# A change to a kernel

A Trainium2 kernel in raw Bass. Each change is traced through the code before it is run; then its result is given, and at the end why.

## The inputs

From the reference program:

~~~python
D_MODEL = 2048
BATCH = 1
SEQ = 256
DEPTH = 1
BRANCH_W = D_MODEL // 2
N_BRANCH = 3
RW_HEAD = 64
RW_HEADS = BRANCH_W // RW_HEAD
RW_DECAY_RANK = 64
RW_AAA_RANK = 64
RW_LN_EPS = 64e-5
RW_COLS = 4 * BRANCH_W + RW_DECAY_RANK + RW_AAA_RANK
SSD_HEAD = 64
SSD_HEADS = BRANCH_W // SSD_HEAD
SSD_GROUPS = 4
SSD_STATE = 128
SSD_CONV = 4
SSD_CHUNK = 128
SSD_XBC = BRANCH_W + 2 * SSD_GROUPS * SSD_STATE
SSD_COLS = BRANCH_W + SSD_XBC + SSD_HEADS
SSD_NORM_EPS = 1e-5
SC_CONV = 3
SC_COLS = 4 * BRANCH_W
GATE_COLS = N_BRANCH * D_MODEL
IN_COLS = RW_COLS + SSD_COLS + SC_COLS + GATE_COLS
NORM_EPS = 1e-6
kernel_name = "hybrid_rwkv7_mamba2_shortconv_gated_merge"
_drawn_inputs = setup_inputs
def setup_inputs(seed: int = 0) -> dict:
    key = jax.random.key(seed)
    ks = jax.random.split(key, 24)
    f32 = jnp.float32
    nrm = lambda k, shape, s: jax.random.normal(k, shape, f32) * s
    dt0 = jnp.exp(jax.random.uniform(ks[14], (DEPTH, SSD_HEADS), f32) * (np.log(0.1) - np.log(0.001)) + np.log(0.001))
    return {
        'x': nrm(ks[0], (BATCH, SEQ, D_MODEL), 1.0),
        'norm_w': 1.0 + nrm(ks[1], (DEPTH, D_MODEL), 0.05),
        'w_in': nrm(ks[2], (DEPTH, D_MODEL, IN_COLS), D_MODEL ** -0.5),
        'rw_mu': jax.random.uniform(ks[3], (DEPTH, RW_COLS), f32),
        'rw_w0': jax.random.uniform(ks[4], (DEPTH, BRANCH_W), f32, -6.0, 1.0),
        'rw_w2': nrm(ks[5], (DEPTH, RW_DECAY_RANK, BRANCH_W), 0.5 * RW_DECAY_RANK ** -0.5),
        'rw_a0': nrm(ks[6], (DEPTH, BRANCH_W), 0.5),
        'rw_a2': nrm(ks[7], (DEPTH, RW_AAA_RANK, BRANCH_W), 0.5 * RW_AAA_RANK ** -0.5),
        'rw_kk': 0.85 + nrm(ks[8], (DEPTH, BRANCH_W), 0.05),
        'rw_ka': 1.0 + nrm(ks[9], (DEPTH, BRANCH_W), 0.05),
        'rw_rk': nrm(ks[10], (DEPTH, RW_HEADS, RW_HEAD), 0.1),
        'rw_ln_w': 1.0 + nrm(ks[11], (DEPTH, BRANCH_W), 0.05),
        'rw_ln_b': nrm(ks[12], (DEPTH, BRANCH_W), 0.01),
        'ssd_conv_w': nrm(ks[13], (DEPTH, SSD_CONV, SSD_XBC), SSD_CONV ** -0.5),
        'ssd_conv_b': nrm(ks[15], (DEPTH, SSD_XBC), 0.01),
        'ssd_dt_bias': dt0 + jnp.log(-jnp.expm1(-dt0)),
        'ssd_a_log': jnp.log(jax.random.uniform(ks[16], (DEPTH, SSD_HEADS), f32, 1.0, 16.0)),
        'ssd_d': 1.0 + nrm(ks[17], (DEPTH, SSD_HEADS), 0.1),
        'ssd_norm_w': 1.0 + nrm(ks[18], (DEPTH, BRANCH_W), 0.05),
        'sc_conv_w': nrm(ks[19], (DEPTH, SC_CONV, BRANCH_W), SC_CONV ** -0.5),
        'w_branch': nrm(ks[20], (DEPTH, N_BRANCH, BRANCH_W, D_MODEL), BRANCH_W ** -0.5),
        'w_out': nrm(ks[21], (DEPTH, D_MODEL, D_MODEL), D_MODEL ** -0.5),
        'final_norm_w': 1.0 + nrm(ks[22], (D_MODEL,), 0.05),
    }
def setup_inputs(seed=0):
    import zlib
    import numpy as np
    out = dict(_drawn_inputs(seed))
    spreads = {}
    factors = {'rw_w2': 8.0,
     'rw_kk': 28.144,
     'rw_ka': 4.437,
     'rw_ln_w': 5.436,
     'rw_ln_b': 41.175,
     'ssd_conv_b': 8.0,
     'ssd_d': 2.846,
     'ssd_norm_w': 3.939}
    for name, (base, spread) in spreads.items():
        noise = np.random.default_rng([zlib.crc32(name.encode()), seed]).standard_normal(out[name].shape)
        drawn = base * np.exp(spread * noise) if base else spread * noise
        out[name] = __import__('jax').numpy.asarray(drawn.astype(out[name].dtype))
    for name, factor in factors.items():
        out[name] = (out[name] * factor).astype(out[name].dtype)
    return out
~~~

## The kernel

This version passes the check below. Parts that the changes do not touch are left out, as marked.

~~~python
from contextlib import ExitStack
import numpy as np
import concourse.bass as bass
from concourse import mybir
F32 = mybir.dt.float32
F32R = mybir.dt.float32r
ALU = mybir.AluOpType
ACT = mybir.ActivationFunctionType
AX = mybir.AxisListType
P = 128
D = 2048
T = 256
W = 1024
KT = D // P
CT = W // P
NG, NS = 4, 128
RW0 = 0
RANKS = 4 * W
SSD0 = RANKS + 128
DT0 = SSD0 + 2 * W + 2 * NG * NS
SC0 = DT0 + 16
GATE0 = SC0 + 4 * W
EXP_M_HALF = float(np.exp(-0.5))
RING = 4
KC = 4
CW = 256
OW = 512
OUT_BANK = (2, 0, 2, 0)
X_BANK = (4, 5, 6, 7, 0, 1)
BLK = 16
CL = 64
NC = T // CL
CPB = P // CL
MU, W0, A0, KK, KA, RK, LNW, LNB, NW, SNW = 0, 33, 41, 49, 57, 65, 73, 81, 89, 105
ROWS0 = 113
CVW, CVB, SCW = 128, 192, 208
ROWS1 = 104
PRE_STRIPS = 7
PRE = PRE_STRIPS * 4
ITER = 20
LAST = 12
MAIN_END = PRE + 7 * ITER + LAST
GATES = 12
GATE_Q = 8
GATE_END = MAIN_END + 3 * 4 * GATES
CHUNKS = GATE_END + 8 * 4
PRE_TILES = 2 * PRE_STRIPS
ITER_TILES = 10
LAST_TILES = 6
MAIN_TILES = PRE_TILES + 7 * ITER_TILES + LAST_TILES
SLOTS = 2 * ITER
AHEAD = 2
ORDER = (1, 0, 2, 3)
V_P1 = 18
V_ST = V_P1 + 6
V_XT = V_ST + 1
V_VAR = V_ST + NC
def build_program(nc, x, norm_w, w_in, rw_mu, rw_w0, rw_w2, rw_a0, rw_a2, rw_kk, rw_ka, rw_rk, rw_ln_w, rw_ln_b,
# ... lines 59 to 61 left out
    with ctx:
        def sb(name, shape, dt=F32):
            return ctx.enter_context(nc.sbuf_tensor(name, shape, dt))
        def sem(name):
            return ctx.enter_context(nc.semaphore(name))
# ... lines 67 to 84 left out
        def lot(a, n=1):
            return lots[:, a, :] if n == 1 else lots[:, a:a + n, :]
        def flat(a, n):
            return lots[:, a:a + n, :].rearrange("p a t -> p (a t)")
# ... lines 89 to 96 left out
        ksq, nrm, rin, bon = (lot(n) for n in range(13, 17))
# ... lines 98 to 110 left out
        yc, ysq = lot(29), lot(12)
# ... lines 112 to 144 left out
        head1 = sb("head1", [P, P])
# ... lines 146 to 149 left out
        eps3 = sb("eps3", [P, 4])
# ... lines 151 to 170 left out
        acs_d = nc.dram_tensor("acs_rows", (CT, 2 * T), F32, kind="Internal").ap()
        ps = ctx.enter_context(nc.psum_tensor("ps", [P, 8, 512], F32))
        A, B, C, E = (ps[:, n, :] for n in range(4, 8))
        def side(n):
            return slice(64 * n, 64 * n + 64)
        def quad(n):
            return slice(32 * n, 32 * n + 32)
        def block_at(copy, i, *function):
            return copy(t64[quad(i), :, 32 * (i % 2):32 * (i % 2) + 32].rearrange("p (e b) n -> p e b n", e=2),
                        ps[quad(i), 4:6, 0:64].rearrange("p e (b n) -> p e b n", b=2), *function)
        BANKS = (0, 2, 0, 0, 2)
# ... lines 182 to 208 left out
        def _(sp):
# ... lines 210 to 215 left out
            def slot_free(c):
                sp.wait_ge(lo_done, c - (RING - 1))
            def strip(c, cols, widths=(P, P), first=False, quarters=range(4)):
                for q in quarters:
                    if not first:
                        slot_free(c + q)
                    for at, c0, w in ((0, cols[0], widths[0]), (P, cols[1], widths[1])):
                        src = w_in[0, q * KC * P:(q + 1) * KC * P, bass.ds(c0, w)].rearrange("(k p) c -> p k c", p=P)
                        sp.dma_start(raw[:, q, :, at:at + w], src).then_inc(raw_in[q], 16)
            def block_chunk(c, slot, src):
                slot_free(c)
                for k in (1, 0):
                    sp.dma_start(raw_o[:, slot, k, :], src(k)).then_inc(raw_in[slot], 16)
            def load_lora(j):
                sp.dma_start(lorat[0:64, 0, :], rw_w2[0, :, bass.ds(j * P, P)]).then_inc(lora_in, 16)
                sp.dma_start(lorat[64:128, 1, :], rw_a2[0, :, bass.ds(j * P, P)]).then_inc(lora_in, 16)
# ... lines 232 to 241 left out
            def load_acs(j):
                sp.dma_start(acb[:].rearrange("p e t -> p (e t)"), acs_d[bass.ds(j, 1), :].broadcast_to([P, 2 * T])
                             ).then_inc(s["acb_in"], 16)
            def main(j, last):
                c = PRE + j * ITER
                strip(c, (SSD0 + W + j * P, SSD0 + j * P))
# ... lines 248 to 275 left out
                        def src(k):
                            if y < GATE_Q:
                                return w_in[0, (2 * y + k) * P:(2 * y + k + 1) * P, bass.ds(i * OW + (GATE0 + br * D), OW)]
                            kt = 2 * (y - GATE_Q) + k
                            return w_branch[0, br, kt * P:(kt + 1) * P, bass.ds(i * OW, OW)]
# ... lines 281 to 289 left out
            def store(b, lo, hi):
                sp.dma_start(out[0, b * P:(b + 1) * P, lo:hi], z[:, b, lo:hi]).then_inc(s["stored"], 16)
# ... lines 292 to 305 left out
        def _(pool):
            gp = nc.gpsimd
            for t, v in ((ident[:], 0.0), (mask4, 1.0), (m16s, 1.0), (m16b, 1.0), (head1[:], 1.0),
# ... lines 309 to 311 left out
                gp.memset(t, v)
            gp.memset(eps3[:, 2:3], 1e-5).then_inc(s["const_z"], 1)
            pool.wait_ge(s["const_z"], 1)
            gp.affine_select(out=ident[:], in_=ident[:], compare_op=ALU.not_equal, fill=1.0, base=0,
# ... lines 316 to 337 left out
            def kk_unit(j):
                pool.wait_ge(s["kk_ok"], j + 1)
                pool.wait_ge(s["kk_rin"], j + 1)
                gp.tensor_tensor(kh, kk, krin, ALU.mult).then_inc(s["kh_ok"], 1)
            def main(j, last):
                pool.wait_ge(s["kh_ok"], j + 1)
                pool.wait_ge(s["sig_wa"], j + 1)
                gp.tensor_tensor(bv, kh, sga[:, 1, :], ALU.mult).then_inc(s["bv_ok"], 1)
                pool.wait_ge(tile_out, j * ITER_TILES + PRE_TILES + 6)
                gp.tensor_tensor(scx[:, 2:2 + T], scb[:, 1, :], scb[:, 2, :], ALU.mult).then_inc(s["sc_cx"], 1)
                if not last:
                    kk_unit(j + 1)
# ... lines 350 to 357 left out
            for j in range(CT):
                last = gp.tensor_tensor(sqs[:, j, :], o[:, 1, j, :], o[:, 1, j, :], ALU.mult)
            last.then_inc(s["sq_ok"], 1)
        @block.scalar
        def _(act):
# ... lines 363 to 370 left out
            act.wait_ge(s["x_sq"], 1)
            sc.activation(rowst[:, 2:3], rowst[:, 0:1], ACT.Sqrt, scale=1.0 / D, bias=eps3[:, 0:1]).then_inc(s["x_rt"], 1)
            for h in range(2):
                act.wait_ge(first_x_in[1 + h], 16)
# ... lines 375 to 380 left out
            act.wait_ge(s["x_sq"], 4)
            sc.activation(rowst[:, 3:4], rowst[:, 8:9], ACT.Sqrt, scale=1.0 / D, bias=rowst[:, 9:10]).then_inc(s["x_rt"], 1)
            def split_hi(c, slot, use, width=CW, first=False):
                act.wait_ge(raw_in[slot], use * 32)
                if not first:
                    act.wait_ge(chunk_used, c - (RING - 1))
                sc.activation(whi[:, slot, :, 0:width], raw[:, slot, :, 0:width], ACT.Copy).then_inc(hi_done, 1)
# ... lines 388 to 392 left out
            def low(strip, t, bank, dst):
                if t == 0:
                    act.wait_ge(tile_done, strip + 1)
                else:
                    act.wait_ge(chunk_used, strip * 4 + 4)
                sc.activation(dst, ps[:, bank + t, T:2 * T], ACT.Copy).then_inc(low_out, 1)
            def first_tap(ch, src, dst):
                sc.activation(dst, src[:, 0:T], ACT.Identity, scale=prm[:, bass.ds(ch + CVW, 1)],
                              bias=prm[:, bass.ds(ch + CVB, 1)]).then_inc(s["tap_ok"], 1)
            def low_shift(a, t, bank, strip):
                low(strip, t, bank, pq[:, ORDER[2 * a + t], 1:1 + T])
            def kept(j, w):
                act.wait_ge(tile_out, PRE_TILES + j * ITER_TILES - 3 + ORDER[w])
                sc.activation(qq[:, w, :], pq[:, w, 1:1 + T], ACT.Copy, scale=omm[:, bass.ds(j + w * CT, 1)]
                              ).then_inc(s["qq_ok"], 1)
            for k in range(KT):
                act.wait_ge(s["x_tr"], k + 1)
                sc.activation(hhi[:, k, :], ps[:, X_BANK[k % 6], 0:T], ACT.Copy,
                              scale=prm[:, NW + k:NW + k + 1]).then_inc(s["h_hi"], 1)
                if k in (3, 7, 11):
                    split_hi(1 + k // 4, 1 + k // 4, 1, P + 16, first=True)
            act.wait_ge(s["prm_d"], 1)
            def kk_scale(j):
                act.wait_ge(s["shifted"], j * 4 + 1)
                sc.activation(ksq, sh[:, 1, :], ACT.Square, scale=prm[:, bass.ds(j + KK, 1)]).then_inc(s["kk_sq"], 1)
                sc.activation(kk, sh[:, 1, :], ACT.Copy, scale=prm[:, bass.ds(j + KK, 1)]).then_inc(s["kk_ok"], 1)
            def kk_root(j):
                act.wait_ge(s["kk_max"], j + 1)
                sc.activation(knrm, ksq, ACT.Sqrt).then_inc(s["kk_rt"], 1)
            def half_logits(j):
                act.wait_ge(s["lora_mm"], j + 1)
                sc.activation(tanhs[:, 0, :], A[:, 0:T], ACT.Tanh, scale=0.5, bias=halfb[:, bass.ds(j, 1)])
                sc.activation(tanhs[:, 1, :], C[:, 0:T], ACT.Tanh, scale=0.5,
                              bias=halfb[:, bass.ds(j + CT, 1)]).then_inc(s["tanh_wa"], 1)
                act.wait_ge(s["tanh_wa"], j + 1)
                sc.activation(sga, tanhs, ACT.Identity, scale=0.5, bias=eps3[:, 3:4]).then_inc(s["sig_wa"], 1)
            for c in range(PRE):
                n = c + AHEAD
# ... lines 431 to 445 left out
                if c == 4:
# ... lines 447 to 449 left out
                    act.wait_ge(dtp_in, 32)
                    sc.activation(dts[:, 0, :], ps[0:16, 3, T:2 * T], ACT.Identity, bias=dtc[:, 0:1]).then_inc(low_out, 1)
                    act.wait_ge(tile_out, 1)
                    sc.activation(qq[:, 0, :], pq[:, 0, 1:1 + T], ACT.Copy, scale=omm[:, 32:33]).then_inc(s["qq_ok"], 1)
                if c % 4 == 0 and 8 <= c <= 20:
                    for t in range(2):
# ... lines 456 to 465 left out
                    for t in range(2):
                        m = 2 * (c // 4 - 2) + t
                        act.wait_ge(s["bc_s"], 3 * m + 3)
                        sc.activation((cvt, cvt2)[t], (cv, cv2)[t], ACT.Tanh, scale=0.5).then_inc(s["bc_th"], 1)
                if c == 24:
                    for t in range(2):
# ... lines 472 to 474 left out
                if c == 23:
# ... lines 476 to 478 left out
                    act.wait_ge(s["dt_v"], 1)
                    sc.activation(dts[:, 2, :], dts[:, 1, :], ACT.Exp, scale=-1.0).then_inc(s["dt_e"], 1)
                    sc.activation(dtc[:, 2:3], dtc[:, 1:2], ACT.Exp).then_inc(s["dt_ae"], 1)
                    act.wait_ge(s["dt_v"], 2)
# ... lines 483 to 486 left out
            def gate_split(n, i, y):
                base = MAIN_END + n * 4 * GATES
                split_hi(base + i * GATES + y, (base + y) % RING, (base + y) // RING + 1 + i * (GATES // RING))
            def sigmoids(n, i, first=False):
                if first:
                    act.wait_ge(tile_out, MAIN_TILES)
                for b in range(2):
                    g = 8 * n + i * 2 + b
                    if b == 0:
                        act.wait_ge(tile_done, i + (4 * n + MAIN_TILES // 2 + 1))
                    else:
                        act.wait_ge(chunk_used, i * GATES + (MAIN_END + n * 4 * GATES + GATE_Q))
                    if not first:
                        act.wait_ge(s["gy_ok"], g - 1)
                    sc.activation(sgt[:, b, :], ps[:, 2 + b, :], ACT.Sigmoid).then_inc(tile_out, 1)
            def main(j, last):
# ... lines 503 to 506 left out
                def split(c):
                    split_hi(base + c, c % RING, PRE // RING + j * (ITER // RING) + c // RING + 1)
                for t in range(2 * (LAST + GATES) if last else SLOTS):
# ... lines 510 to 521 left out
                    if t == 0:
                        act.wait_ge(s["cum"], j + 1)
                        sc.activation(steps[:, :, 1:], ls.rearrange("p (c t) -> p c t", c=NC), ACT.Exp, scale=-EXP_M_HALF)
                        sc.activation(gg, ls, ACT.Exp, scale=EXP_M_HALF).then_inc(s["exps"], 1)
                        for half in range(2):
                            low_shift(1, half, BANKS[4], strip0 - 1)
# ... lines 528 to 531 left out
                    if t == 26:
                        act.wait_ge(s["bon_ok"], j + 1)
                        sc.activation(bon, bon, ACT.Identity, bias=prm[:, bass.ds(j + LNB, 1)]).then_inc(s["bon_b"], 1)
                        act.wait_ge(s["shifted"], j * 4 + 4)
                        sc.activation(s2g, sh[:, 3, :], ACT.Tanh, scale=0.5).then_inc(s["halved"], 1)
                    if t == 5:
                        act.wait_ge(s["tr_vk"], j + 1)
# ... lines 539 to 541 left out
                        def by_head(src):
                            return src.rearrange("p e (b n) -> p e b n", b=2)
# ... lines 544 to 549 left out
                    if t == 17:
                        act.wait_ge(tile_out, nt + 2)
                        sc.activation(zp[:, 1, :], zp[:, 0, :], ACT.Tanh, scale=0.5).then_inc(s["halved"], 1)
                    if t == 10:
                        act.wait_ge(s["acb_in"], j * 16 + 16)
# ... lines 555 to 560 left out
                        act.wait_ge(s["seg_ok"], j + 1)
                        sc.activation(seg, seg, ACT.Exp, scale=-1.0).then_inc(s["seg_e"], 1)
                    if t == V_XT + 1:
                        act.wait_ge(s["x_tr2"], j + 1)
                        sc.activation(xst.rearrange("p b n -> p (b n)"), E[:, 0:T], ACT.Copy,
                                      scale=0.5).then_inc(s["xst_ok"], 1)
                    if t == 16:
                        low(strip0 + 1, 0, BANKS[1], scb[:, 0, :])
# ... lines 569 to 587 left out
                        act.wait_ge(s["h_mm"], j + 1)
                        for i in (0, 2):
                            op = sc.activation(t64[quad(i), :, 32:64], A[quad(i), 0:P].rearrange("p (q n) -> p q n", q=4), ACT.Copy)
                        op.then_inc(s["h_ok"], 1)
                    if t == V_P1 + 4:
                        act.wait_ge(s["x_s"], j * 3 + 3)
                        sc.activation(cvt, cv, ACT.Tanh, scale=0.5).then_inc(s["halved"], 1)
                    if t == V_P1 + 4:
                        act.wait_ge(s["uw_mm"], j + 1)
                        sc.activation(uw.rearrange("p (e b) n -> p e (b n)", e=2), ps[:, 4:6, 0:T], ACT.Copy).then_inc(s["uw_ok"], 1)
                    if t == 23:
                        low(strip0 + 2, 0, BANKS[2], scb[:, 2, :])
                        low(strip0 + 2, 1, BANKS[2], scb[:, 3, :])
                    if t == V_P1 + 5:
                        act.wait_ge(s["yz_mm"], j + 1)
                        sc.activation(yz.rearrange("p q (c n) -> p c q n", c=CPB),
                                      ps[:, 4:6, 0:T].rearrange("p c (q n) -> p c q n", q=4), ACT.Copy).then_inc(s["yz_ok"], 1)
                    if t == 24:
                        act.wait_ge(tile_out, nt + 6)
                        sc.activation(scc, scb[:, 3, :], ACT.Tanh, scale=0.5).then_inc(s["halved"], 1)
                        if t // 2 < nchunks:
                            split(t // 2 + AHEAD)
                    if t == 28:
                        act.wait_ge(s["sc_f"], j + 1)
                        sc.activation(ohi[:, bass.ds(j, 1), :], scf.unsqueeze(1), ACT.Copy).then_inc(s["oc_hi"], 1)
                    if t == V_ST + NC - 1:
                        act.wait_ge(s["y_mm"], j + 1)
                        for e in range(2):
                            h = slice(64 * e, 64 * e + 64)
                            op = sc.activation(yc[h, :].rearrange("p (c n) -> p c n", c=NC),
                                               B[h, :].rearrange("p (c x) -> p c x", c=NC)[:, :, h], ACT.Copy)
                        op.then_inc(s["yc_ok"], 1)
                        act.wait_ge(s["yc_ok"], j + 1)
                        sc.activation(ysq, yc, ACT.Square).then_inc(s["ysq_ok"], 1)
                    if t == V_VAR + 1:
                        act.wait_ge(s["var_mm"], j + 1)
                        sc.activation(nrm, C[:, 0:T], ACT.Sqrt, scale=1.0 / 64, bias=eps3[:, 1:2]).then_inc(s["var_rt"], 1)
                    if t == 31 and not last:
                        low_shift(0, 0, BANKS[3], strip0 + 3)
                        kept(j + 1, 1)
                    if t == 32 and not last:
                        kk_scale(j + 1)
                        low_shift(0, 1, BANKS[3], strip0 + 3)
                    if t == 33 and not last:
                        kept(j + 1, 0)
                    if t == 35 and not last:
                        kk_root(j + 1)
                        half_logits(j + 1)
            with act.Fori(0, CT - 1) as j:
                main(j, False)
            main(CT - 1, True)
            def split_merged(i):
                act.wait_ge(s["mt"], i + 1)
                src = ps[:, 4 + 2 * (i % 2):6 + 2 * (i % 2), :].rearrange("p a (k t) -> p (a k) t", k=2)
                sc.activation(hhi[:, 4 * i:4 * i + 4, :], src, ACT.Copy).then_inc(s["m_hi"], 1)
            for n in range(3):
                if n > 0:
                    base = MAIN_END + n * 4 * GATES
                    act.wait_ge(s["gn_ok"] if n == 1 else s["oa_ok"], CT)
                    act.wait_ge(chunk_used, base)
                    for half in range(2):
                        r = slice(4 * half, 4 * half + 4)
                        sc.activation(ohi[:, r, :], o[:, 2 - n, r, :], ACT.Copy).then_inc(s["osp_hi"], 1)
                def gates(i, tail=False, group_norm=False):
                    for y in range(GATES):
                        gate_split(n, i, y + AHEAD)
                        if y == GATE_Q:
                            sigmoids(n, i)
                        if tail and y in (9, 10):
                            act.wait_ge(chunk_used, GATE_END - GATES + GATE_Q)
                            split_merged(y - 9)
                        if group_norm and y == 6:
                            for g in range(4):
                                act.wait_ge(s["gn_mm"], g + 1)
                                sc.activation(sqs[:, g, :], ps[:, 4 + g, 0:T], ACT.Sqrt, scale=1.0 / 256,
                                              bias=eps3[:, 2:3]).then_inc(s["gn_rt"], 1)
                if n == 0:
                    gates(1, group_norm=True)
# ... lines 666 to 670 left out
            def outs(i, tail):
                for y in range(AHEAD + 1, 8 if tail else 8 + AHEAD + 1):
                    if i == 0 and y == 5:
                        split_merged(3)
                    split_hi(GATE_END + i * 8 + y, y % RING, GATE_END // RING + 1 + i * 2 + y // RING)
                for b in range(1 if tail else 2):
                    act.wait_ge(s["out_ok"], i * 2 + (b + 1))
                    sc.activation(sqd[:, b, :], xtok[:, b, bass.ds(i * OW, OW)], ACT.Square,
                                  accum_out=rowst[:, bass.ds(i + (8 + 4 * b), 1)]).then_inc(s["f_sq"], 1)
            for i in range(3):
                outs(i, False)
            sc.activation(rowst[:, 6:7], eps3[:, 0:1], ACT.Sqrt)
            outs(3, True)
            def row_root(b):
                act.wait_ge(s["f_sum"], b + 1)
                sc.activation(rowst[:, 2 + b:3 + b], rowst[:, b:b + 1], ACT.Sqrt, scale=1.0 / D, bias=eps3[:, 0:1]
                              ).then_inc(s["f_act"], 1)
                act.wait_ge(s["f_rs"], b + 1)
            row_root(0)
            act.wait_ge(s["z_ok"], 7)
            sc.activation(z[:, 0, 1024:D], z[:, 0, 1024:D], ACT.Copy, scale=rowst[:, 4:5]).then_inc(s["f_hi"], 1)
            act.wait_ge(s["out_ok"], 8)
            sc.activation(sqd[:, 1, :], xtok[:, 1, 3 * OW:4 * OW], ACT.Square, accum_out=rowst[:, 15:16]).then_inc(s["f_sq"], 1)
            row_root(1)
            act.wait_ge(s["z_ok"], 8)
            for q in (2, 3):
                part = z[:, 1, q * OW:(q + 1) * OW]
                sc.activation(part, part, ACT.Copy, scale=rowst[:, 5:6]).then_inc(s["f_hi"], 1)
            act.wait_ge(s["f_hi"], 3)
            act.dma_start(out[0, P:2 * P, 3 * OW:D], z[:, 1, 3 * OW:D]).then_inc(s["stored"], 16)
        @block.vector
        def _(dve):
# ... lines 703 to 705 left out
            def token_scale(b):
                dve.wait_ge(s["x_rt"], b + 1)
                v.reciprocal(rowst[:, 4 + b:5 + b], rowst[:, 2 + b:3 + b]).then_inc(s["x_rs"], 1)
                dve.wait_ge(s["x_rs"], b + 1)
                ts(rdiag[:, b, :], ident[:], rowst[:, 4 + b:5 + b], None, ALU.mult).then_inc(s["x_n"], 1)
# ... lines 711 to 727 left out
            def split_lo(c, slot, width=CW):
                dve.wait_ge(hi_done, c + 1)
                tt(wlo[:, slot, :, 0:width], raw[:, slot, :, 0:width], whi[:, slot, :, 0:width].bitcast(F32),
                   ALU.subtract).then_inc(lo_done, 1)
            def fold(n, bank, dst, rows=P, half=None):
                dve.wait_ge(low_out, n + 1)
                tt(dst, ps[0:rows, bank, 0:T], dst if half is None else half, ALU.add).then_inc(tile_out, 1)
            def fold_shift(j, w, bank):
                fold(PRE_TILES + j * ITER_TILES - 4 + ORDER[w], bank, pq[:, w, 1:1 + T])
            def conv(done, at, ch, src, dst):
                for k in range(1, 4):
                    if k > 1:
                        dve.wait_ge(done, at + k - 1)
                    stt(dst, src[:, k:k + T], prm[:, bass.ds(ch + (CVW + 16 * k), 1)], dst, ALU.mult, ALU.add).then_inc(done, 1)
# ... lines 742 to 752 left out
            def shift(j, w):
                dve.wait_ge(s["qq_ok"], j * 4 + 2 + ORDER[w])
                stt(sh[:, w, :], pq[:, w, 0:T], prm[:, bass.ds(j + (MU + w * CT), 1)], qq[:, w, :], ALU.mult, ALU.add
                    ).then_inc(s["shifted"], 1)
            def kk_floor(j):
                dve.wait_ge(s["kk_mm"], j + 1)
                ts(ksq, B[:, 0:T], 1e-24, None, ALU.max).then_inc(s["kk_max"], 1)
            def kk_recip(j):
                dve.wait_ge(s["kk_rt"], j + 1)
                v.reciprocal(krin, knrm).then_inc(s["kk_rin"], 1)
            def decays(j):
                dve.wait_ge(s["sig_wa"], j + 1)
                v.tensor_tensor_scan(ls, restart[:], sga[:, 0, :], 0.0, ALU.mult, ALU.add).then_inc(s["cum"], 1)
# ... lines 766 to 827 left out
            def gate_split(n, i, y):
                base = MAIN_END + n * 4 * GATES
                split_lo(base + i * GATES + y, (base + y) % RING)
            def gated(n, i):
                for b in range(2):
# ... lines 833 to 841 left out
                    else:
                        tt(gy[:, b, :], sgt[:, b, :], ps[:, b, :], ALU.mult).then_inc(s["gy_ok"], 1)
                        dve.wait_ge(s["gy_ok"], g + 1)
                        tt(m, m, gy[:, b, :], ALU.add).then_inc(s["mg_ok"], 1)
            def main(j, last):
                base = PRE + j * ITER
                nt = PRE_TILES + j * ITER_TILES
                nchunks = LAST if last else ITER
                def col(at):
                    return prm[:, bass.ds(j + at, 1)]
                def scores():
                    both = ps[:, 4:6, :].rearrange("p e (b a t) -> p e b a t", b=2, a=4)
                    dve.wait_ge(s["score_mm"], j + 1)
                    tt(adt[:].rearrange("p (b e) t -> p e b t", b=2), both[:, :, :, 2, :],
                       m16c[:].unsqueeze(1).unsqueeze(1).broadcast_to([P, 2, 2, CL]), ALU.mult).then_inc(s["adt_ok"], 1)
                    dve.wait_ge(s["adt_ok"], j + 1)
                    v.tensor_reduce(ad[:], adt[:].rearrange("p q (b u) -> p q u b", u=BLK), AX.X, ALU.add
                                    ).then_inc(s["ad_ok"], 1)
                    for e in range(2):
                        tt(s4[:, e:4:2, :], ps[:, 4 + e, :].rearrange("p (b n) -> p b n", b=2),
                           mask64[:].rearrange("p a t -> p (a t)").unsqueeze(1).broadcast_to([P, 2, 4 * CL]), ALU.mult
                           ).then_inc(s["score_ok"], 1)
                def solve_step(k):
                    r = 7 - k
                    prod = sol_m[:, 0:2 * k * k].rearrange("p (h t i) -> p h t i", h=2, i=k)
                    n = sol_n8[:, :, 17 * r + 1:17 * r + 1 + k]
                    x = sol_t8[:, :, 33 * (r + 1):33 * (r + 1) + 32 * k].rearrange("p h (i t) -> p h t i", t=32)[:, :, 0:k, :]
                    if k > 1:
                        dve.wait_ge(s["sol_r"], j * 9 + k - 1)
                    tt(prod, n.unsqueeze(2).broadcast_to([32, 2, k, k]), x, ALU.mult).then_inc(s["sol_p"], 1)
                    dve.wait_ge(s["sol_p"], j * 9 + k)
                    v.tensor_reduce(sol_t8[:, :, 33 * r + 1:33 * r + 1 + k], prod, AX.X, ALU.add).then_inc(s["sol_r"], 1)
                def solve_corner(k):
                    a, b = slice(0, 8), slice(8, 16)
                    prod = sol_m[:, 0:512].rearrange("p (r t i) -> p r t i", r=8, i=8)
                    left, right, dst = ((sol_n[:, a, b], sol_t[:, b, b], sol_w[:]) if k == 8 else
                                        (sol_t[:, a, a], sol_w[:], sol_t[:, a, b]))
                    dve.wait_ge(s["sol_r"], j * 9 + k - 1)
                    tt(prod, left.unsqueeze(2).broadcast_to([32, 8, 8, 8]),
                       right.rearrange("p i t -> p t i").unsqueeze(1).broadcast_to([32, 8, 8, 8]), ALU.mult
                       ).then_inc(s["sol_p"], 1)
                    dve.wait_ge(s["sol_p"], j * 9 + k)
                    v.tensor_reduce(dst, prod, AX.X, ALU.add).then_inc(s["sol_r"], 1)
                def seg_times(e, b):
                    r = slice(0, T) if b == 0 else slice(T, 384)
                    return stt(seg[:, e, r].unsqueeze(1), seg[:, e, r].unsqueeze(1),
                               dat[:, 1, b, bass.ds(2 * j + e, 1)],
                               scm[:, bass.ds(j // 2, 1), r], ALU.mult, ALU.mult)
                for t in range(2 * (LAST + GATES) if last else SLOTS):
# ... lines 891 to 902 left out
                        def by_chunk(src):
                            return src.rearrange("p (b c t) -> p b c t", b=2, c=CPB)
# ... lines 905 to 1041 left out
                    if t == 32:
                        dve.wait_ge(s["var_rt"], j + 1)
                        v.reciprocal(rin, nrm).then_inc(s["ln_v"], 1)
                    if t == 33 and not last:
                        shift(j + 1, 0)
# ... lines 1047 to 1063 left out
            def split_merged(i):
                r = slice(4 * i, 4 * i + 4)
                dve.wait_ge(s["m_hi"], i + 1)
                src = ps[:, 4 + 2 * (i % 2):6 + 2 * (i % 2), :].rearrange("p a (k t) -> p (a k) t", k=2)
                tt(hlo[:, r, :], src, hhi[:, r, :].bitcast(F32), ALU.subtract).then_inc(s["m_lo"], 1)
# ... lines 1069 to 1105 left out
                def residual(b):
                    if b == 0:
                        dve.wait_ge(s["out_mm"], i + 1)
                    else:
                        dve.wait_ge(chunk_used, i * 8 + (GATE_END + 8))
                    tt(xtok[:, b, cols], ps[:, OUT_BANK[i] + b, :], xtok[:, b, cols], ALU.add).then_inc(s["out_ok"], 1)
                def weighted(b):
                    dve.wait_ge(s["out_ok"], i * 2 + (b + 1))
                    tt(z[:, b, cols], xtok[:, b, cols], fnw[:, cols], ALU.mult).then_inc(s["z_ok"], 1)
                def row_scale(b):
                    dve.wait_ge(s["f_sq"], 7 + b)
                    v.tensor_reduce(rowst[:, b:b + 1], rowst[:, 8 + 4 * b:12 + 4 * b], AX.X, ALU.add).then_inc(s["f_sum"], 1)
                    dve.wait_ge(s["f_act"], b + 1)
                    v.reciprocal(rowst[:, 4 + b:5 + b], rowst[:, 2 + b:3 + b]).then_inc(s["f_rs"], 1)
                    dve.wait_ge(s["f_rs"], b + 1)
                def scaled(b, q):
                    part = z[:, b, q * OW:(q + 1) * OW]
                    ts(part, part, rowst[:, 4 + b:5 + b], None, ALU.mult).then_inc(s["f_ok"], 1)
# ... lines 1124 to 1144 left out
        def _(pe):
# ... lines 1146 to 1150 left out
            def x_tile(k, b):
                return mm(ps[:, X_BANK[k % 6], b * P:(b + 1) * P], xtok[:, b, k * P:(k + 1) * P], rdiag[:, b, :],
                          start=True, stop=True)
# ... lines 1154 to 1162 left out
            pe.wait_ge(s["prm_ok"], 1)
            def triple(bank, rows, wcol, slot, k, kt, first, last, ready=lambda: None):
                mm(ps[0:rows, bank, :], whi[:, slot, k, wcol], hx[:, kt].rearrange("p a t -> p (a t)"), start=first, stop=False,
                   skip_group_check=True)
                ready()
                return mm(ps[0:rows, bank, 0:T], wlo[:, slot, k, wcol], hhi[:, kt, :], start=False, stop=last,
                          skip_group_check=True)
            def half_chunk(c, slot, q, t, bank, ready=lambda: None):
                if t == 0:
                    pe.wait_ge(lo_done, c + 1)
                for k in range(KC):
                    kt = q * KC + k
                    op = triple(bank + t, P, slice(t * P, t * P + P), slot, k, kt, kt == 0, kt == 4 * KC - 1,
                                ready if k == KC - 1 else lambda: None)
                if q == 3 and t == 0:
                    op.then_inc(tile_done, 1)
                if t == 1:
                    op.then_inc(chunk_used, 1)
            def norm_and_logits(j):
                pe.wait_ge(s["kk_sq"], j + 1)
                mm(B[:, 0:T], head1[:], ksq, start=True, stop=True).then_inc(s["kk_mm"], 1)
                pe.wait_ge(lora_in, j * 32 + 32)
                mm(A[:, 0:T], lorat[0:64, 0, :], lr[0:64, :], start=True, stop=True)
                mm(C[:, 0:T], lorat[64:128, 1, :], lr[64:128, :], start=True, stop=True).then_inc(s["lora_mm"], 1)
# ... lines 1187 to 1242 left out
                q, nq = (y, GATE_Q) if gate else (y - GATE_Q, GATES - GATE_Q)
                dst, r = ps[:, (2 if gate else 0) + b, :], slice(b * P, b * P + P)
                for k in range(2):
                    kt = 2 * q + k
                    mm(dst, xh[:, kt, r], whi_o[:, slot, k, :], start=kt == 0, stop=False)
                    mm(dst, xh[:, kt, r], wlo_o[:, slot, k, :], start=False, stop=False)
                    op = mm(dst, xl[:, kt, r], whi_o[:, slot, k, :], start=False, stop=kt == 2 * nq - 1)
                if b == 1:
                    op.then_inc(chunk_used, 1)
                elif q == nq - 1:
                    op.then_inc(tile_done if gate else y_done, 1)
            def merged_by_channel(i):
                pe.wait_ge(s["mg_ok"], 8 + 2 * i + 2)
                if i >= 2:
                    pe.wait_ge(s["m_lo"], i - 1)
                for k in range(4):
                    for b in range(2):
                        op = tr(ps[:, 4 + 2 * (i % 2) + k // 2, (k % 2) * T + b * P:(k % 2) * T + b * P + P],
                                merged[:, b, (4 * i + k) * P:(4 * i + k + 1) * P], ident[:])
                op.then_inc(s["mt"], 1)
            def main(j, last):
                base = PRE + j * ITER
                nt = PRE_TILES + j * ITER_TILES
                free = (nt - 3, nt - 1, nt + 1, nt + 5, nt + 3)
                def scores():
                    for b in range(2):
                        for m, src in ((0, kd), (1, bd)):
                            for e in range(2):
                                r = side(e)
                                for c in range(CPB):
                                    u = slice(CL * c, CL * c + CL)
                                    at = b * T + m * P
                                    op = mm(ps[u, 4 + e, at:at + P].rearrange("p (w t) -> p w t", w=2),
                                            src[r, b * P + CL * c:b * P + CL * c + CL], kr[r, b, :, u], start=True, stop=True)
                    op.then_inc(s["score_mm"], 1)
                def ready_behind(t):
                    if t == V_P1 + 1:
                        pe.wait_ge(s["p1_ok"], j + 1)
                    if t == V_P1 + 2:
                        pe.wait_ge(s["t1_ok"], j + 1)
                        pe.wait_ge(s["xv_ok"], j + 1)
                    if t == V_P1 + 3:
                        pe.wait_ge(s["g_ok"], j + 1)
                        pe.wait_ge(s["t64_ok"], j * 2 + 2)
                    if t == V_P1 + 4:
                        pe.wait_ge(s["h_ok"], j + 1)
                    if t == V_P1 + 5:
                        pe.wait_ge(s["uw_ok"], j + 1)
                        pe.wait_ge(s["bon_ok"], j + 1)
                def outputs(q):
                    for c in range(CPB):
                        for f in range(2):
                            mm(ps[side(f), 4 + c, q * 64:q * 64 + 64], uw[side(c), 2 * (q % 2) + q // 2, side(f)],
                               s4[side(c), q, 3 * CL:4 * CL], start=q == 0, stop=False, skip_group_check=True)
                def transition(b, bank, col):
                    for e in range(2):
                        for c in range(CPB):
                            for f in range(2):
                                mm(ps[side(f), bank + c, col + e * 64:col + e * 64 + 64], uw[side(c), 2 * e + b, side(f)],
                                   kdbd[side(c), b, 1, side(e)], start=b == 0 and e == 0, stop=False, skip_group_check=True)
                    for e in range(2):
                        for c in range(CPB):
                            op = mm(ps[side(1 - e), bank + c, col + e * 64:col + e * 64 + 64], vt[side(c), b, e, :],
                                    kdbd[side(c), b, 0, side(e)], start=False, stop=True, skip_group_check=True)
                    return op
                for t in range(2 * (LAST + GATES) if last else SLOTS):
                    if last and t // 2 >= LAST:
                        gate_half(0, 0, t // 2 - LAST, t % 2, first=True)
                    else:
                        c, a = t // 2, t // 8
                        if t % 8 < 2:
                            pe.wait_ge(tile_out, free[a] + t % 2)
                        half_chunk(base + c, c % RING, c % 4, t % 2, BANKS[a], lambda: ready_behind(t))
                    if t == 33 and not last:
                        pe.wait_ge(s["var_rt"], j + 1)
                        norm_and_logits(j + 1)
                    if t == 4:
# ... lines 1320 to 1325 left out
                        for b in range(2):
                            for w, right in enumerate((centre, ident)):
                                for c in range(CPB):
                                    for e in range(2):
                                        r = side(e)
                                        left = kr[r, b, 0, side(c)] if w else sh[r, 2, b * P + CL * c:b * P + CL * c + CL]
                                        op = mm(ps[side(c ^ e if w else c), 6 + e, T + P * w + 64 * b:T + P * w + 64 * b + 64],
                                                left, right[r, r], start=True, stop=True)
                        op.then_inc(s["tr_vk"], 1)
                    if t == V_P1:
# ... lines 1336 to 1339 left out
                        pe.wait_ge(s["tx_ok"], j + 1)
                        mm(E[:, T:2 * T], head1[:], bon, start=True, stop=True).then_inc(s["rk_mm"], 1)
                        for b in range(2):
                            for c in range(CPB):
# ... lines 1344 to 1379 left out
                    if t == V_P1 + 4:
                        for b in range(2):
                            for h in range(2):
                                for e in range(2):
                                    op = mm(ps[side(h ^ e), 4 + e, b * P:b * P + P], t64[side(h), 2 * e + b, :],
                                            xx[side(h), (2 * b + e) * P:(2 * b + e) * P + P], start=True, stop=True)
                        op.then_inc(s["uw_mm"], 1)
                    if t == V_P1 + 5:
                        outputs(0)
                        transition(0, 6, 0)
                        for w in (1, 0):
                            for e in range(2):
                                op = mm(ps[side(e), 6, T:T + 64], kdbd[side(0), 0, w, side(e)],
                                        uw[side(0), 2 * e, side(1 - e)] if w else vt[side(0), 0, e, :],
                                        start=False, stop=w == 0, skip_group_check=True)
                        op.then_inc(s["nm_mm"], 1)
                        transition(1, 4, T).then_inc(s["nm_mm"], 1)
                        for q in range(1, 4):
                            outputs(q)
                        for q in range(4):
                            for c in range(CPB):
                                op = mm(ps[side(1 - q % 2), 4 + c, q * 64:q * 64 + 64], vt[side(c), q // 2, q % 2, :],
                                        s4[side(c), q, CL:2 * CL], start=False, stop=True, skip_group_check=True)
                        op.then_inc(s["yz_mm"], 1)
                    if V_ST <= t < V_ST + NC - 1:
                        c = t - V_ST + 1
                        b = c // CPB
                        pe.wait_ge(s["state_ok"], j * (NC - 1) + c)
                        if c == 1:
                            pe.wait_ge(s["yz_ok"], j + 1)
                            pe.wait_ge(s["nm_ok"], j * 2 + 2)
                        else:
                            pe.wait_ge(s["z_in"], j + 1)
                        if c < NC - 1:
                            mm(A[:, 0:P], nm[:, b, c % CPB].rearrange("p e n -> p (e n)"), st[:, c].rearrange("p e n -> p (e n)"),
                               start=True, stop=True).then_inc(s["state_mm"], 1)
                        for g in () if c == 1 else (0, 1, 2) if c == 2 else (3,):
                            u = slice(CL * (g % CPB), CL * (g % CPB) + CL)
                            op = mm(B[:, P * g:P * g + P], st[:, g].rearrange("p e n -> p (e n)"),
                                    yz[:, 2 * (g // CPB):2 * (g // CPB) + 2, u], start=True, stop=True)
                        if c == NC - 1:
                            op.then_inc(s["y_mm"], 1)
                    if t == V_XT:
                        pe.wait_ge(s["xs_ok"], j + 1)
                        pe.wait_ge(s["nm_ok"], j * 2 + 2)
                        for b in range(2):
                            op = tr(E[:, b * P:b * P + P], xs2[:, b * P:b * P + P], ident[:])
                        op.then_inc(s["x_tr2"], 1)
                    if t == V_VAR:
                        pe.wait_ge(s["ysq_ok"], j + 1)
                        mm(C[:, 0:T], head1[:], ysq, start=True, stop=True).then_inc(s["var_mm"], 1)
                        pe.wait_ge(s["xst_ok"], j + 1)
                        pe.wait_ge(s["seg_g"], j + 1)
                        for e in range(2):
                            h = slice(64 * e, 64 * e + 64)
                            mm(E[h, T:2 * T], xst[:, 0, h], seg[:, e, 0:T], start=True, stop=False, skip_group_check=True)
                            op = mm(E[h, T + P:2 * T], xst[:, 1, h], seg[:, e, T:384], start=False, stop=True,
                                    skip_group_check=True)
                        op.then_inc(s["yb_mm"], 1)
            with pe.Fori(0, CT - 1) as j:
                main(j, False)
            main(CT - 1, True)
            for n in range(3):
                def gates(i, tail=False, group_norm=False):
                    for y in range(GATES):
                        for b in range(2):
                            gate_half(n, i, y, b)
                        if tail and y < 2:
                            merged_by_channel(y)
                        if group_norm and 1 <= y <= 4:
                            g = y - 1
                            pe.wait_ge(s["sq_ok"], 1)
                            mm(ps[:, 4 + g, 0:T], ones[:], sqs[:, 2 * g, :], start=True, stop=False)
                            mm(ps[:, 4 + g, 0:T], ones[:], sqs[:, 2 * g + 1, :], start=False, stop=True
                               ).then_inc(s["gn_mm"], 1)
                    if tail:
                        merged_by_channel(2)
                if n == 0:
                    gates(1, group_norm=True)
                with pe.Fori(2 if n == 0 else 0, 3) as i:
                    gates(i)
                gates(3, tail=n == 2)
            def outs(i):
                order = [(y, b) for y in range(8) for b in range(2)]
                if i == 3:
                    order[13], order[14] = order[14], order[13]
                for y, b in order:
# ... lines 1467 to 1492 left out
NAMES = ["x", "norm_w", "w_in", "rw_mu", "rw_w0", "rw_w2", "rw_a0", "rw_a2", "rw_kk", "rw_ka", "rw_rk", "rw_ln_w",
         "rw_ln_b", "ssd_conv_w", "ssd_conv_b", "ssd_dt_bias", "ssd_a_log", "ssd_d", "ssd_norm_w", "sc_conv_w",
         "w_branch", "w_out", "final_norm_w"]
def kernel(**inputs):
# ... lines 1497 to 1500 left out
    for name in NAMES:
        a = np.ascontiguousarray(inputs[name])
        arrays[f"in_{name}"] = a
        args.append(nc.dram_tensor(f"in_{name}", a.shape, mybir.dt.from_np(a.dtype), kind="ExternalInput").ap())
    args.append(nc.dram_tensor("out_y", (1, T, D), F32, kind="ExternalOutput").ap())
# ... lines 1506 to 1509 left out
~~~

## The check

Each version is built for the chip and then run in the instruction-level simulator with its race detector on. The run must end, and the outputs must be finite and agree with the reference within bounds. A version can fail by a data race, a semaphore race, a deadlock, NaN or inf, wrong values, a read of memory that it has not written, or a refusal by the build. The simulator fills memory that was never written with NaN and refuses most reads of bytes that still belong to an earlier tile.

## Change 1, to the kernel above

~~~diff
--- before.py
+++ after.py
@@ -621,7 +621,11 @@
                         sc.activation(ysq, yc, ACT.Square).then_inc(s["ysq_ok"], 1)
                     if t == V_VAR + 1:
                         act.wait_ge(s["var_mm"], j + 1)
-                        sc.activation(nrm, C[:, 0:T], ACT.Sqrt, scale=1.0 / 64, bias=eps3[:, 1:2]).then_inc(s["var_rt"], 1)
+                        sc.activation(nrm[:, 0:P], C[:, 0:P], ACT.Sqrt, scale=1.0 / 64, bias=eps3[:, 1:2])
+                        for e in range(2):
+                            op = sc.activation(nrm[side(e), P:T], B[side(1 - e), P:T], ACT.Sqrt, scale=1.0 / 64,
+                                               bias=eps3[side(e), 1:2])
+                        op.then_inc(s["var_rt"], 1)
                     if t == 31 and not last:
                         low_shift(0, 0, BANKS[3], strip0 + 3)
                         kept(j + 1, 1)
@@ -1276,6 +1280,8 @@
                                             src[r, b * P + CL * c:b * P + CL * c + CL], kr[r, b, :, u], start=True, stop=True)
                     op.then_inc(s["score_mm"], 1)
                 def ready_behind(t):
+                    if t == V_VAR:
+                        pe.wait_ge(s["ysq_ok"], j + 1)
                     if t == V_P1 + 1:
                         pe.wait_ge(s["p1_ok"], j + 1)
                     if t == V_P1 + 2:
@@ -1426,8 +1432,13 @@
                             op = tr(E[:, b * P:b * P + P], xs2[:, b * P:b * P + P], ident[:])
                         op.then_inc(s["x_tr2"], 1)
                     if t == V_VAR:
-                        pe.wait_ge(s["ysq_ok"], j + 1)
-                        mm(C[:, 0:T], head1[:], ysq, start=True, stop=True).then_inc(s["var_mm"], 1)
+                        if last:
+                            pe.wait_ge(s["ysq_ok"], j + 1)
+                        for h in range(2):
+                            for e in range(2):
+                                op = mm(ps[side(e ^ h), 6 - h, h * P:h * P + P], head1[side(e), side(e)],
+                                        ysq[side(e), h * P:h * P + P], start=True, stop=True)
+                        op.then_inc(s["var_mm"], 1)
                         pe.wait_ge(s["xst_ok"], j + 1)
                         pe.wait_ge(s["seg_g"], j + 1)
                         for e in range(2):
~~~

### Trace

1. Hunks in order.
 - ACT at `t == V_VAR + 1`: one Sqrt of `C[:, 0:T]` becomes three Sqrts: `C[:, 0:P]`, then for each e `B[side(1 - e), P:T]` into `nrm[side(e), P:T]`, with bias `eps3[side(e), 1:2]`. One `var_rt` increment, on the last.
 - PE `ready_behind`: a new branch at `t == V_VAR` waits for `ysq_ok >= j + 1`.
 - PE at `t == V_VAR`: the wait before the matmul stays only for `last`. One 128x128 matmul into bank 6 becomes four 64x64 ones into banks 6 and 5. One `var_mm` increment, on the last.

2. Constants. NC = 256/64 = 4, V_ST = 18 + 6 = 24, V_XT = 25, V_VAR = 28. A, B, C, E are banks 4, 5, 6, 7. SLOTS = 40. The last trip has 48 slots, and slots from 24 up call `gate_half`.

3. PE matmuls by hand, from `ps[side(e ^ h), 6 - h, h * P:h * P + P]`:
 - h=0, e=0: bank 6, partitions 0-63, columns 0-127, rows 0-63 of `head1` and `ysq`.
 - h=0, e=1: bank 6, partitions 64-127, columns 0-127, rows 64-127.
 - h=1, e=0: bank 5, partitions 64-127, columns 128-255, rows 0-63 of `ysq[:, 128:256]`.
 - h=1, e=1: bank 5, partitions 0-63, columns 128-255, rows 64-127.
 Operand pairs start on the same partition and row tiles sit at 0 or 64, so the tile positions are legal.

4. Is the arithmetic the same? `head1` feeds the per-head norms of `kk`, with 64-channel heads, so it is taken as block diagonal (its fill is in left-out lines). The diagonal block gives a head's sum replicated over its 64 output rows. `C[side(e), 0:P]` holds head e's sums for the first 128 tokens. `B[side(1-e), P:T]` holds head e's sums for the last 128, because h=1 writes `side(e ^ 1)`. ACT reads `B[side(1 - e), P:T]` into `nrm[side(e), P:T]`, so head e's sums return to head e. Scale 1/64 and the eps column are unchanged, and `nrm` is covered: columns 0-127 on all partitions, 128-255 on both sides. The values agree.

5. Do two row tiles collide in a bank? The Trainium skill's PSUM page measured the TensorE case as an error when different row tiles write one bank × 32-partition quadrant; it also quotes a stricter vendor rule, per bank. Here the two writes to bank 6 use disjoint quadrants, and so do the two to bank 5. Each quadrant of a bank is met by one row tile. The printed `uw_mm` loop has the same arrangement: `ps[side(h ^ e), 4 + e, ...]` from rows `side(h)`, two row tiles in a bank at disjoint quadrants. Nothing here adds a new kind of overlap. Before the four comes a chunk or gate matmul into banks 0-3, and after them come full-height matmuls into bank 7.

6. `start=True` flags: each clears bits in its bank and its own two quadrants. Open groups at t=28 are the chunk groups: `BANKS[3]` = 0, so bank 0 and 1, or gate banks in the last trip. The y groups in bank 5 closed with `stop=True` at t=26. No sum is lost.

7. Who still reads bank 5 when the h=1 writes land? At t=25 and 26 PE writes `B[:, P * g:P * g + P]` for g = 0..3, and ACT at t=27 reads all four chunks into `yc`. Columns 128-255 of B hold chunk g=1 of that, so this is a real write-after-read. ACT's order is `yc` with `yc_ok`, then `act.wait_ge(s["yc_ok"], j + 1)`, then `ysq` with `ysq_ok`. PE's new writes stand behind `ysq_ok >= j + 1`. The read has completed by then.

8. Does that wait exist on every trip? Non-last: `half_chunk(..., lambda: ready_behind(t))` always calls `ready` when `k == KC - 1`; at t=28 the call lands between the two parts of the last triple, in front of the four matmuls in program order. Last: slot 28 takes `gate_half`, with no `ready_behind`, and `if last: pe.wait_ge(...)` supplies it. j = 0 waits for 1, j = 3 for 4, j = 7 for 8. Both paths hold it.

9. Can the earlier wait deadlock? `ysq_ok` needs ACT t=27, hence `y_mm` from PE t=26. ACT's split shown near there, `split(t // 2 + AHEAD)` at t=24, takes chunk 14 and needs `chunk_used` of base + 11, met by t=21. The wait moved forward past only one matmul, and half 0 of chunk 14 (q=2) raises neither `tile_done` nor `chunk_used`. Nothing that ACT needs lies between the old place and the new one.

10. Other users of bank 5 around t=28. DVE's transition copies are behind `nm_ok`, which PE waits for at t=24 (`c == 1`), and `z_in` is awaited at t=25 before B is first written. Most DVE slots are left out; a DVE reader of B between `y_mm` and these four matmuls does not appear in the printed lines.

11. Next writers of banks 5 and 6. Non-last: t=33 waits for `var_rt >= j + 1`, then `norm_and_logits` writes B, A and C. Is `var_rt` on the third Sqrt enough for the first two? ScalarE is strict FIFO per the Trainium skill's TensorE page, and `half_logits` likewise reads A and C with one increment on the second. Last: the group-norm matmuls write banks 4 to 7 in `gates(1)`. Their chunks need `lo_done`, produced by DVE behind `dve.wait_ge(s["var_rt"], j + 1)` at its t=32, given the AHEAD spacing (chunk y=1 is split at about t=46). Bank 6 already needed that same order for the old Sqrt; bank 5 now rides on it. Closed so far as `gate_half` can be seen.

12. `var_mm` sits on the fourth matmul. The TensorE page says matmuls start and end in program order, so the value j + 1 covers all four. Only ACT's printed wait consumes it, so the count per trip is still one.

13. Legality of the shifted Sqrts: the input is PSUM partitions 64-127 (e=0), the output SBUF 0-63, the bias `eps3` 0-63; starts are 0 or 64, 64 partitions each, fp32 with unit step. The page's compiler refusal over unequal starts names VectorE instructions with SBUF inputs; for an ACTIVATE with a PSUM input and a bias at another start the Trainium skill does not say. Each operand carries its own start address, so no stated rule is broken. `side`, `B`, `C` and `nrm` are bound in the enclosing scope.

14. Write-after-read on `nrm`: DVE's `v.reciprocal(rin, nrm)` at its t=32 precedes the next trip's Sqrts. For j+1 these follow `var_mm`, behind PE's t=33 and later `lo_done` waits, as for the old single Sqrt. `C[:, P:T]` is no longer written here, and its next reader, `half_logits`, follows a full write of `C[:, 0:T]`.

15. Weighing: no fault was found. The riskiest new access is the h=1 write into `B[:, 128:256]`, where `yc`'s data lay; `act.wait_ge(s["yc_ok"], j + 1)` before `ysq`, with PE's `ysq_ok` wait on both paths, closes it. The remaining doubts are the partition-shifted activation and unseen DVE readers of bank 5. The forecast is that the check passes.

Verdict before the run: it passes the check (chance of passing: 82 in 100).

### Result

The version passed the check. It also gave the right result on a Trainium2 chip.

## Why change 1 passed

A near version failed with a data race:

~~~text
PsumBankConflict: PSUM bank conflict (core 0): Activation READ(ps) and the earlier PE WRITE(ps) both use PSUM bank 5, partitions 0-31, and nothing orders them: the earlier instruction is PE instruction #4396 and engine Activation is only synchronized with PE instructions through #4380.
Prior Instruction I-5636 :  PE Matmult out=[dt.float32@ps_set+2688:[[4096, 64], [1, 128]]] in=[dt.float32@lots_set+724096:[[11264, 64], [1, 128]], dt.float32@head1_set+8256:[[128, 64], [1, 64]]] start_tensor_calc=True stop_tensor_calc=True tile_size=(64, 64) tile_position=(64, 0)  update:S[var_mm]++1
[cut]
~~~

From that version to this one:

~~~diff
--- before.py
+++ after.py
@@ -1433,4 +1433,6 @@
                         op.then_inc(s["x_tr2"], 1)
                     if t == V_VAR:
+                        if last:
+                            pe.wait_ge(s["ysq_ok"], j + 1)
                         for h in range(2):
                             for e in range(2):
~~~

The riskiest place is the h=1 pair of matmuls. It now writes `ps[side(e ^ h), 5, 128:256]`, which is `B[:, 128:256]`, where chunk g=1 of the y product waits for ACT's copy into `yc`.

The order kept is: ACT reads B, `yc_ok`, then `ysq`, then `ysq_ok`, for which PE waits before the four matmuls. On trips 0 to 6 the wait is in `ready_behind`, which `half_chunk` calls at k=3. On the last trip slots 24 to 47 run `gate_half` in place of `half_chunk`, so slot 28 never reaches `ready_behind`; `if last: pe.wait_ge(s["ysq_ok"], j + 1)` supplies the wait.

The near version lacks exactly those two lines. Its PE write is at element 2688 = 5·512 + 128, tile position (64, 0), with `var_mm`: h=1, e=1. The conflict on partitions 0-31 falls on the last trip, the only one that the two lines touch. Its reader is likely the `yc` copy for e=0; the part of the message shown here does not print the ACT instruction. The Sqrts wait for `var_mm`, so they are ordered behind that write.

The deciding rule, in the message and the Trainium skill's PSUM page, is that two engines may not touch one bank and 32-partition quadrant unordered.

The trace in hindsight. The forecast was right. Step 8 decided it, by taking the two paths apart and finding that only `if last` guards slot 28 on the last trip; step 7 had named the right bytes and reader. 

Step 11 closes three Sqrts under one increment by "ScalarE is strict FIFO", which the Trainium skill says of the queue, not in so many words of completion; its last-trip part rests on left-out `gate_half` lines, as step 10 does on left-out DVE slots. Step 4 guesses the fill of `head1`. The simulator pass settles these for the checker. The chip's right result settles step 13's doubt, the Sqrt that reads partitions 64-127 and writes 0-63, for this form.

To carry over. When a matmul is moved to a PSUM bank that another engine has just read, find its wait on every branch that reaches it: a wait put inside a callback is absent on the trip whose slots call a different helper.
